# A change to a kernel

A Trainium2 kernel in raw Bass. Each change is traced through the code before it is run; then its result is given, and at the end why.

## The inputs

From the reference program:

~~~python
D_MODEL = 1024
BATCH = 1
SEQ = 256
DEPTH = 2
F32 = jnp.float32
RMS_EPS = 1e-6
NEG = -1e30
N_ATTN_HEADS = 8
ATTN_HEAD_DIM = 64
ATTN_WIDTH = N_ATTN_HEADS * ATTN_HEAD_DIM
REL_BUCKETS = 32
REL_MAX_DIST = 1024
SSD_HEADS = 24
SSD_HEAD_DIM = 64
SSD_INNER = SSD_HEADS * SSD_HEAD_DIM
SSD_GROUPS = 4
SSD_STATE = 128
SSD_CONV = 4
SSD_CHUNK = 128
SSD_XBC = SSD_INNER + 2 * SSD_GROUPS * SSD_STATE
SWA_KV_HEADS = 2
SWA_WINDOW = 128
SWA_BLOCK = 128
GDN_HEADS = 12
GDN_HEAD_DIM = 128
GDN_INNER = GDN_HEADS * GDN_HEAD_DIM
GDN_CONV = 4
GDN_CHUNK = 64
MOBA_BLOCK = 256
MOBA_TOPK = 3
MOBA_QBLOCK = 128
FFN_DIM = 2816
FFN_CONV = 3
MIX_WIDTH = SSD_INNER + ATTN_WIDTH
AB_SIZES = (SSD_INNER, SSD_XBC, SSD_HEADS, ATTN_WIDTH, SWA_KV_HEADS * ATTN_HEAD_DIM, SWA_KV_HEADS * ATTN_HEAD_DIM)
AB_COLS = sum(AB_SIZES)
AB_SPLITS = tuple(int(v) for v in np.cumsum(AB_SIZES)[:-1])
CD_COLS = sum(CD_SIZES)
CD_SPLITS = tuple(int(v) for v in np.cumsum(CD_SIZES)[:-1])
~~~

The reference program's inputs, by name, type and shape:

~~~text
x: float32 [1, 256, 1024]
c: float32 [1, 1024]
rel_bias: float32 [32, 8]
norm_w: float32 [2, 4, 1024]
ada_w: float32 [2, 1024, 6144]
ada_b: float32 [2, 6144]
ab_w_in: float32 [1, 1024, 4888]
ab_w_out: float32 [1, 2048, 1024]
ssd_conv_w: float32 [1, 4, 2560]
ssd_conv_b: float32 [1, 2560]
ssd_dt_bias: float32 [1, 24]
ssd_a_log: float32 [1, 24]
ssd_d: float32 [1, 24]
ssd_norm_w: float32 [1, 1536]
swa_sinks: float32 [1, 8]
cd_w_in: float32 [1, 1024, 7704]
cd_w_out: float32 [1, 2048, 1024]
gdn_conv_w: float32 [1, 4, 4608]
gdn_dt_bias: float32 [1, 12]
gdn_a_log: float32 [1, 12]
gdn_norm_w: float32 [1, 128]
ffn_w_up: float32 [2, 1024, 5632]
ffn_conv_w: float32 [2, 3, 5632]
ffn_conv_b: float32 [2, 5632]
ffn_w_down: float32 [2, 2816, 1024]
~~~

## The kernel

This version passes the check below. Parts that the changes do not touch are left out, as marked.

~~~python
from contextlib import ExitStack
import numpy as np
import concourse.bass as bass
from concourse import mybir
F32 = mybir.dt.float32
F32R = mybir.dt.float32r
ACT = mybir.ActivationFunctionType
ALU = mybir.AluOpType
AX = mybir.AxisListType
ds = bass.ds
P = 128
D_MODEL, SEQ = 1024, 256
# ... lines 13 to 15 left out
SSD_H, SSD_P, SSD_G = 24, 64, 4
HPG = SSD_H // SSD_G
GH, GD, GC = 12, 128, 64
# ... lines 19 to 94 left out
def build(nc, w_dram, ada_dram, x_dram, prm_dram, row_dram, cst_dram, bucket_dram, rel_dram, scratch, gain_scratch, out_dram):
    with ExitStack() as ctx:
        sem = lambda name: ctx.enter_context(nc.semaphore(name))
        cursor = [-(-nc.sbuf_base // 32) * 32]
        def sb(name, shape, dt=F32, at=None):
            size = int(np.prod(shape[1:])) * 4
            off = cursor[0] if at is None else at
            t = nc.alloc_sbuf_tensor_at(name, [P] + list(shape[1:]), dt, offset=off)
            if at is None:
                cursor[0] += -(-size // 32) * 32
            return t
# ... lines 106 to 109 left out
        KB = 1024
# ... lines 111 to 126 left out
        arena = region(78 * KB)
# ... lines 128 to 185 left out
        NS = NB * GH
        v_tok = sb("v_tok", [P, NB, GH, GD], at=arena + 48 * KB)
        k_tok = sb("k_tok", [P, NB, GH, GD], at=arena + 36 * KB)
        attn_t = sb("attn_t", [P, NS, GC], at=arena + 60 * KB)
        state = sb("state", [P, GH, GD], at=arena + 72 * KB)
# ... lines 191 to 195 left out
        block_inv = sb("block_inv", [P, 2, BASE, BASE], at=at_lo)
        block_tmp = sb("block_tmp", [P, 2, BASE, BASE], at=at_lo + 2 * KB)
        block_rows = sb("block_rows", [P, 2, 4, BASE, BASE], at=at_lo + 4 * KB)
        block_cols = sb("block_cols", [P, 2, 4, BASE, BASE], at=at_hi)
        off = sb("off", [P, NS, GC], at=arena + 66 * KB)
        egc = sb("egc", [P, NS, P], at=extra)
# ... lines 202 to 207 stand in the diff
        o_t = sb("o_t", [P, 3, 4, P], at=arena)
        PB = [ctx.enter_context(nc.psum_tensor(f"proj{i}", [P, 512], F32)) for i in range(4)]
        AB = [ctx.enter_context(nc.psum_tensor(f"acc{i}", [P, 512], F32)) for i in range(4)]
        BANKS = PB + AB
        ada_ps = AB[3]
        def C(name, a=0, n=None, p0=0, p1=P):
# ... lines 214 to 216 left out
        acc = lambda k: AB[k // 2][:, (k % 2) * SEQ:(k % 2 + 1) * SEQ]
        y_bank = lambda a, b: AB[2 * b + a]
        tile_at = lambda k: 18 + k if k < 4 else k - 4
        in_landed = [sem(f"in_landed{i}") for i in range(6)]
        ada_early = sem("ada_early")
        ada_mids, ada_late = sem("ada_mids"), sem("ada_late")
        hankel_landed, out_stored = sem("hankel_landed"), sem("out_stored")
        w_landed = [sem(f"w_landed{i}") for i in range(4)]
        ada_landed = [sem(f"ada_landed{i}") for i in range(8)]
        w_rounded, w_split, w_used = sem("w_rounded"), sem("w_split"), sem("w_used")
        ada_rows_mm, ada_copied = sem("ada_rows_mm"), sem("ada_copied")
        ada_terms, ada_added, mods_read = sem("ada_terms"), sem("ada_added"), sem("mods_read")
        dve_step = sem("dve_step")
        prm_turned, prm_ready, c_ready = (sem(n) for n in ("prm_turned", "prm_ready", "c_ready"))
        vec_mm, vec_copied = sem("vec_mm"), sem("vec_copied")
        gain_made, g_turned, g_copied, scratch_stored, g_landed = (sem(n) for n in ("gain_made", "g_turned", "g_copied", "scratch_stored", "g_landed"))
        y_first, y_sqd, y_part, y_root, y_scaled, x_ready = (
            sem(n) for n in ("y_first", "y_sqd", "y_part", "y_root", "y_scaled", "x_ready"))
        x_sq, x_part, x_root, x_diag, x_turned, h_plain, h_scaled, h_rounded, h_ready = (
            sem(n) for n in ("x_sq", "x_part", "x_root", "x_diag", "x_turned", "h_plain", "h_scaled", "h_rounded", "h_ready"))
        d_high, d_rows = sem("ssd_high"), sem("ssd_rows")
        z_silu = sem("z_silu")
        dt_read, conv_first, conv_taps, conv_done = (sem(n) for n in ("dt_read", "conv_first", "conv_taps", "conv_done"))
        copied = sem("copied")
        dt_copied, dt_turned, v0_copied, v0_turned = (sem(n) for n in ("dt_copied", "dt_turned", "v0_copied", "v0_turned"))
        up_first, up_taps, gelu_done, prod_done, g_rounded, g_ready = (
            sem(n) for n in ("up_first", "up_taps", "gelu_done", "prod_done", "g_rounded", "g_ready"))
        s_scored, s_biased, s_max, s_exp, s_norm = (sem(n) for n in ("s_scored", "s_biased", "s_max", "s_exp", "s_norm"))
        s_turned, s_copied, s_out, s_rounded, s_ready = (
            sem(n) for n in ("s_turned", "s_copied", "s_out", "s_rounded", "s_ready"))
        gate_abs, gate_exp, gate_ln, gate_ready = (sem(n) for n in ("gate_abs", "gate_exp", "gate_ln", "gate_ready"))
        d_item_mm, d_item, d_cum_mm, d_cum, d_tail, d_xd = (sem(n) for n in ("ssd_item_mm", "ssd_item", "ssd_cum_mm", "ssd_cum", "ssd_tail", "ssd_xd"))
        d_decay_mm, d_diff, d_shifted, d_decay, d_mmat, d_y_mm, d_y = (
            sem(n) for n in ("ssd_decay_mm", "ssd_diff", "ssd_shifted", "ssd_decay", "ssd_mmat", "ssd_y_mm", "ssd_y"))
        d_gated, d_sq, d_sum, d_root, d_inv, d_spread, d_mix, d_rounded, mix_ready = (
            sem(n) for n in ("ssd_gated", "ssd_sq", "ssd_sum", "ssd_root", "ssd_inv", "ssd_spread", "ssd_mix", "ssd_rounded", "mix_ready"))
        q_sqd, q_summed, q_read, k_sqd, k_root = (
# ... lines 254 to 267 stand in the diff
            sem(n) for n in ("o_sqd", "o_root", "o_scaled", "o_turned", "o_mixed", "o_rounded"))
        o_split = sem("o_split")
        freed = {}
        totals = {}
        for name, (n0, cnt) in PARTS.items():
            key = {"dt": (dt_read, 1), "conv": (conv_taps, 3), "up": (up_taps, 2)}.get(name[:-1], (copied, 1))
            if name[:-1] in ("out", "down"):
                continue
# ... lines 276 to 284 left out
        banks = {n: BANKS[bank_id(n)] for n in freed}
        before = {n: max((m for m in freed if m < n and bank_id(m) == bank_id(n)), default=None) for n in freed}
# ... lines 287 to 309 left out
            return w_hi[:, s], w_lo[:, s], raw[:, n % 4, 4 * a:4 * a + 4]
        def ada_slots(m, count=1):
            if 8 <= m < 16:
                return (ada_first if m < 12 else ada_ssd)[:, m % 4:m % 4 + count], 16
            units_ = next(q for q in ADA_RINGS if m in q)
# ... lines 315 to 321 stand in the diff
        names = {}
        def S(name, a=0, n=48, p0=0, p1=P):
            names.setdefault(name, len(names))
            assert len(names) <= 34
            return small[p0:p1, names[name], a:a + n]
        NORM_AT = {"y_ms": 0, "y_part": 4, "y_rms": 6, "y_inv": 8, "x_ms": 10, "x_rms": 12, "x_inv": 14, "root_table": 16, "x_part": 17}
        M = lambda name, a, n: S("norm", NORM_AT[name] + a, n)
# ... lines 329 to 335 left out
        O_BANK = (AB[3], PB[2])
        Y_BANK = (AB[2], AB[3], PB[2])
# ... lines 338 to 368 left out
        DIFF_ON_DVE = (2, 5, 8, 11)
# ... lines 370 to 372 left out
        def _(sp):
# ... lines 374 to 424 left out
            for half in range(2):
                for m in range(12, 16):
                    sp.dma_start(ada_slots(m)[0][:, :, 4 * half:4 * half + 4].rearrange("p o a b -> p o (a b)"),
                                 ada_dram[:, m:m + 1, 4 * half * P:4 * half * P + 4 * P]).then_inc(ada_late if half else ada_early, 16)
# ... lines 429 to 495 left out
            sp.wait_ge(c_o, 12)
# ... lines 497 to 518 left out
            for q, (b, c) in enumerate(((0, slice(0, D_MODEL)), (1, slice(0, 512)), (1, slice(512, D_MODEL)))):
# ... lines 520 to 523 left out
        def _(pe):
            def mm(out, a, b, start=True, stop=True):
                return pe.matmul(out, a, b, start=start, stop=stop, skip_group_check=True)
            def ada_quad(i):
                def landed():
                    if i in (2, 3):
                        pe.wait_ge((ada_mids, ada_late)[i - 2], 64)
                        return
                    for m in range(4 * i, 4 * i + 4):
                        pe.wait_ge(ada_landed[m % 8], 16 * (m // 8 + 1 - (m >= 16)))
                if i == 3:
                    pe.wait_ge(ada_early, 64)
# ... lines 536 to 542 stand in the diff
                    for j in range(4):
                        last = mm(quad_rows(i)[32 * j:32 * j + 32, :], bc(c_cols[:, k:k + 1], P, 32), ada_slots(4 * i + j)[0][:, 0, k],
                                  k == 0, k == 7)
                last.then_inc(ada_rows_mm, 1)
            def ada_turn(i):
                pe.wait_ge(ada_copied, 13 if i > 10 else i + 1)
                mm((PB[2] if i > 10 else PB[3])[:, ada_column(i):ada_column(i) + 4], ada_rows[:, i % 2], cst[:, CST["ident"]:CST["ident"] + P:32]).then_inc(ada_added, 4)
            def ada_sums(m, bank):
                p = ada_group(m)
                pe.wait_ge(ada_terms, 8 * p + 8)
                for q in range(len(ADA_GROUPS[p])):
                    last = mm(bank[:, m + q:m + q + 1], ada_buffer(p)[:, q], C("ones", 0, 1))
                last.then_inc(ada_added, len(ADA_GROUPS[p]))
            def ada_with(name, k):
                if isinstance(k, int) and (name, k) in ADA_AFTER:
                    m = ADA_AFTER[name, k]
                    ada_sums(m, ADA_BANK[name])
            def project_first(n, norm):
# ... lines 561 to 565 left out
                for t in range(8):
                    if t in (0, 2):
                        turn_x(norm, 1, (2 + t // 2,))
                    for u, last in zip(both, normed_tile(norm, t, both)):
                        if u == n and t % 4 == 3:
                            last.then_inc(w_used, 1)
                last.then_inc(w_used, 2)
            def normed_tile(norm, t, units_):
                a, q = t // 4, t % 4
                pe.wait_ge(h_rounded, 8 * norm + t + 1)
                for u in units_:
                    if q == 0:
                        pe.wait_ge(w_split, 2 * u + a + 1)
                    if u in DT_UNITS:
                        continue
                    hi, lo, _ = w_half(u, a)
                    mm(banks[u][:, 0:SEQ], hi[:, q], h_hi[:, t], t == 0, False)
                    mm(banks[u][:, 0:SEQ], lo[:, q], h_hi[:, t], False, False)
# ... lines 584 to 596 stand in the diff
                for b in range(NB):
                    for part in range(2):
                        t = part * SEQ + b * P
                        last = mm(bank[:, SEQ + DT_W * b:SEQ + DT_W * b + DT_W], dt_rows[0:2 * DT_W, t:t + P],
                                  C("dt_sum", 0, DT_W, 0, 2 * DT_W), part == 0, part == 1)
                last.then_inc(dt_turned, 1)
            def project(name, some=None, done=0):
                n0 = PARTS[name][0]
                def step(k, i, j):
                    if isinstance(k, int) and k < done:
                        return
                    n = n0 + j
                    if name == "up0" and isinstance(k, int) and k == 3:
# ... lines 610 to 613 left out
                    for a in range(2):
# ... lines 615 to 620 left out
                        last.then_inc(w_used, 1)
                        if name == "conv0" and isinstance(k, int) and (k, a) == (2, 0):
                            turn_dt(0)
                    if name == "conv1" and isinstance(k, int) and k == 1:
# ... lines 625 to 631 left out
            def project_values(some):
                n0, cnt = PARTS["v1"]
                for k in some:
# ... lines 635 to 638 left out
                    for a in range(2):
# ... lines 640 to 646 left out
                        last.then_inc(w_used, 1)
                    ada_with("v1", k)
            def accumulate(post, some):
# ... lines 650 to 662 left out
                for k in some:
                    if k == cnt - 2:
                        for b in range(NB):
                            for u in (k, k + 1):
                                if b == 0:
                                    operand(u)
                                for a in range(2):
# ... lines 670 to 672 left out
                                    if b:
                                        last.then_inc(w_used, 1)
# ... lines 675 to 680 left out
                    for a in range(2):
# ... lines 682 to 684 left out
                        last.then_inc(w_used, 1)
# ... lines 686 to 804 left out
            def ssd():
# ... lines 806 to 818 left out
                for m in range(7):
                    bank = item(m)
# ... lines 821 to 827 left out
                for b in range(NB):
                    bank = item(7 + b)
# ... lines 830 to 916 left out
            def decay_sums():
# ... lines 918 to 921 left out
                last.then_inc(g_cum_mm, 1)
# ... lines 923 to 963 left out
            def gdn():
# ... lines 965 to 971 left out
                for lv in range(LEVELS):
                    for m in range(3):
# ... lines 974 to 979 left out
                        stacks(BANKS[m], off, inv, m).then_inc(i_y_mm, 1)
                    for m in range(3):
# ... lines 982 to 984 left out
                        if not lv:
                            stacks(BANKS[3 + m], inv_t, step_y, m).then_inc(i_z_mm, 1)
                        stacks(BANKS[m], step_y, inv_t, m).then_inc(i_zt_mm, 1)
# ... lines 988 to 990 left out
                def states(n):
                    c, g = SCAN[n]
                    if not c:
                        return
                    if n >= 4:
                        pe.wait_ge(c_resid, n)
                    if n >= 6:
# ... lines 998 to 1004 stand in the diff
                def update(n):
                    c, g = SCAN[n]
                    pe.wait_ge(c_vnew, n + 1)
# ... lines 1008 to 1014 stand in the diff
                    last.then_inc(c_u_mm, 1)
                def solve_and_read(n, m):
                    if n < len(SCAN):
                        c, g = SCAN[n]
                        pe.wait_ge(c_resid, n + 1)
                        if n == 1:
                            pe.wait_ge(zeroed, 8)
                        if n >= 2:
                            pe.wait_ge(c_vnew, n - 1)
                    for q in range(4):
                        if n < len(SCAN):
                            h = 4 * g + q
                            rows_ = slice(0, P) if n else row_half(c)
                            last = mm(solved_bank(n)[row_half(c), q * GD:q * GD + GD], inv_t[rows_, c // 2 * GH + h], resid[rows_, c % 2, n % 2, q])
                            if q == 3:
                                last.then_inc(c_tr_mm, 1)
                        if m >= 0:
                            c_, g_ = SCAN[m]
                            h = 4 * g_ + q
                            last = mm(SCAN_O[m % 3][row_half(c_ + 1), q * GD:q * GD + GD], attn_t[:, c_ // 2 * GH + h],
                                      v_new[:, c_ % 2, g_, q], not c_, True)
                            if q == 3:
                                last.then_inc(c_o_mm, 1)
# ... lines 1038 to 1050 left out
                for n, (g, b) in enumerate(OUT_STEPS):
                    pe.wait_ge(o_scaled, n + 1)
                    pe.wait_ge(*((o_mixed, n - 2) if n >= 3 else (c_o, 10 + n)))
                    for q in range(4):
                        last = mm(PB[1 + n % 3][:, q * P:q * P + P], o_tok[:, b, 4 * g + q], C("ident", GC, P))
# ... lines 1056 to 1065 left out
            for v in range(2):
                last = mm((PB[0], AB[0])[v][0:AH, 0:384], rel[0:33, :], bucket[0:33, v, :])
            last.then_inc(vec_mm, 1)
            ada_quad(0)
            pe.wait_ge(vec_copied, 1)
            for b in range(NB):
                turn_x(0, b, range(4))
# ... lines 1073 to 1084 stand in the diff
            project("k0")
            project("v0")
            attention(0)
            ssd()
            accumulate(0, range(4, MIX_T))
            for i in (11, 12):
                ada_quad(i)
# ... lines 1092 to 1094 left out
            for i in (11, 12):
                ada_turn(i)
            project("up0", done=2)
# ... lines 1098 to 1102 left out
            project("conv1", done=1)
# ... lines 1104 to 1141 left out
        def _(act):
            def ada_copy(i):
# ... lines 1144 to 1146 left out
                act.activation(ada_rows[:, i % 2], quad_rows(i), ACT.Copy).then_inc(ada_copied, 1)
            def round_half(n, a, i=0):
# ... lines 1149 to 1152 left out
                if n - 2 in FIRST:
                    act.wait_ge(w_used, 2 * n - 4)
                elif n > EARLY and n not in FIRST:
                    act.wait_ge(w_used, 8 * i + 2 * n + a - 3)
                hi, _, src = w_half(n, a)
                act.activation(hi, src, ACT.Copy).then_inc(w_rounded, 1)
            def stream(name, before=None, after=None, some=None):
                n0, cnt = PARTS[name]
                def step(k, i, j):
# ... lines 1162 to 1182 left out
                    if before is not None:
                        act.wait_ge(w_used, 8 * i + 2 * n + 2)
# ... lines 1185 to 1197 left out
            def conv(layer):
                dst, base = convs[layer], layer * XBC_T
                cnt = (XBC_T, GQ_T)[layer]
                def first(k, i, j, ps):
                    w = prm[:, ds(PRM[f"conv{layer}_w"] + 3 * cnt + k, 1)]
                    b = prm[:, ds(PRM["conv0_b"] + k, 1)] if layer == 0 else 0.0
                    act.activation(dst[:, ds(k, 1), :], one(ps), ACT.Identity, bias=b, scale=w).then_inc(conv_first, 1)
# ... lines 1205 to 1209 left out
            def up(layer):
                base = 2 * FT * layer
                def first(k, i, j, ps):
                    half, s = j % 2, j // 2 % 2
# ... lines 1214 to 1217 left out
                def finish(k, i, j):
                    s = j // 2 % 2
                    pair = 2 * i + j // 2
# ... lines 1221 to 1235 left out
            def post_norm(post):
                end = 2 * sum(PARTS[POSTS[post]])
                def square(a, b):
                    act.activation(y_junk[:, b, a], y_bank(a, b)[:, :], ACT.Square, scale=D_MODEL ** -0.5,
                                   accum_out=M("y_ms", 2 * a + b, 1)).then_inc(y_sqd, 1)
# ... lines 1241 to 1289 left out
            def attention(layer):
# ... lines 1291 to 1299 left out
                for h in range(AH):
                    if layer and h == 4:
                        act.wait_ge(s_max, 3)
                    act.activation(scores[:, h, 0:SEQ], scores[:, h, 0:SEQ], ACT.Exp, bias=S("neg_max", h, 1),
                                   accum_out=S("prob_sum", h, 1)).then_inc(s_exp, 1)
                    act.activation(scores[:, h, SEQ:384], scores[:, h, SEQ:384], ACT.Exp, bias=S("neg_max", 8 + h, 1),
                                   accum_out=S("prob_sum", 8 + h, 1)).then_inc(s_exp, 1)
# ... lines 1307 to 1312 left out
                if layer == 0:
                    act.activation(S("sink_exp", 0, 16), S("sink_exp", 0, 16), ACT.Exp).then_inc(s_exp, 1)
# ... lines 1315 to 1320 left out
                for h in range(AH):
# ... lines 1322 to 1324 left out
                    act.activation(probs_t[:, h % 4], AB[h % 3][:, 0:384], ACT.Copy).then_inc(s_copied, 1)
# ... lines 1326 to 1336 left out
            def attention_out(layer, t):
                act.wait_ge(s_out, AH * layer + 2 * t + 2)
                act.activation(a_hi[:, 18 + t], O_BANK[t % 2][:, 0:SEQ], ACT.Copy).then_inc(s_rounded, 1)
            def gate_exps(layer):
                n = 48 if layer == 0 else 24
                heads = (SSD_H, GH)[layer]
                act.preload_act_table_set("natural_log_exp_and_others")
                act.wait_ge(gate_abs, layer + 1)
                act.activation(S("e", 0, n), S("abs", 0, n), ACT.Exp, scale=-1.0).then_inc(gate_exp, 1)
                act.activation(S("a", 0, heads), rows[:, ROW[f"a_log{layer}"]:ROW[f"a_log{layer}"] + heads], ACT.Exp).then_inc(gate_exp, 1)
                act.activation(S("be", 0, 24), S("bx", 0, 24), ACT.Exp, scale=-1.0).then_inc(gate_exp, 1)
# ... lines 1348 to 1351 left out
            def copy_z(k, i, j, ps):
                act.activation(zs[:, k], ps, ACT.Copy).then_inc(copied, 1)
# ... lines 1354 to 1359 left out
            def ssd():
                flat = lambda ap: ap.rearrange("p a b -> p (a b)")
                def item(m, dst, width=512):
                    act.wait_ge(d_item_mm, m + 1)
                    act.activation(dst, AB[m % 4][:, 0:width], ACT.Copy).then_inc(d_item, 1)
                for m in range(6):
                    item(m, xs_tok[:, m // 3, 512 * (m % 3):512 * (m % 3) + 512])
                    if m == 2:
                        act.wait_ge(d_cum, 1)
                        act.activation(S("tail", 0, 24), S("tail", 0, 24), ACT.Exp).then_inc(d_tail, 1)
                item(6, flat(b_tok[:, :, :]))
                act.activation(cum_t[0:64].rearrange("p a b -> p (a b)"), PB[2][0:64, P:3 * P], ACT.Copy).then_inc(d_high, 1)
# ... lines 1372 to 1378 left out
                for n in range(12):
# ... lines 1380 to 1394 left out
                    act.activation(flat(lmat[:, n % 2]), flat(lmat[:, n % 2]), ACT.Exp,
                                   scale=1.0 if n in DIFF_ON_DVE else -1.0).then_inc(d_decay, 1)
# ... lines 1397 to 1401 left out
                for g in range(SSD_G):
                    act.wait_ge(d_gated, g + 1)
                    act.activation(y_sq[:, g], y_ssd[:, 3 * g:3 * g + 3], ACT.Square).then_inc(d_sq, 1)
# ... lines 1405 to 1408 left out
                act.activation(group_rms[:, :], PB[2][:, 0:256], ACT.Sqrt, bias=EPS, scale=1.0 / 384).then_inc(d_root, 1)
                for g in range(SSD_G):
                    stream("out0", some=(2 + g,))
                    act.wait_ge(d_mix, g + 1)
                    act.activation(a_hi[:, 3 * g:3 * g + 3], y_mix[:, 3 * g:3 * g + 3], ACT.Copy).then_inc(d_rounded, 1)
            def square(n):
                if n >= 3:
                    act.wait_ge(q_summed, n - 2)
                act.activation(q_sq[:, n % 3], conv1[:, 2 * n:2 * n + 2], ACT.Square).then_inc(q_sqd, 1)
            def key_squares(n):
# ... lines 1419 to 1421 left out
                for q in range(4):
                    act.activation(k_junk[:, q], AB[n % 4][:, q * P:q * P + P], ACT.Square,
                                   accum_out=S("k_sum", 4 * n + q, 1)).then_inc(k_sqd, 1)
            def key_root():
                act.wait_ge(k_sqd, 24)
# ... lines 1427 to 1435 stand in the diff
                act.activation(flat(egc[:, 4 * n:4 * n + 4]), AB[n % 4][:, :], ACT.Exp)
                d_ = flat(dec[:, 4 * n:4 * n + 4])
                act.activation(d_, d_, ACT.Exp).then_inc(g_decay, 1)
            def gdn():
                flat = lambda ap: ap.rearrange("p a b -> p (a b)")
# ... lines 1441 to 1443 left out
                for q in range(2):
                    r = slice(32 * q, 32 * q + 32)
                    act.activation(block_rows[r, :, q], block_inv[r], ACT.Copy).then_inc(b_moved, 1)
                for q in range(2):
                    r = slice(32 * q, 32 * q + 32)
                    act.activation(block_cols[r, :, q], block_inv[r].rearrange("p j r c -> p j c r"), ACT.Copy).then_inc(b_moved, 1)
                stream("z1", z_to_silu, some=(5,))
                for u, bank in enumerate(BLOCK_BANKS[0:4]):
                    act.wait_ge(b_mm, u + 2)
                    act.activation(block_dst(inv, u), block_src(bank), ACT.Copy).then_inc(b_moved, 1)
                stream("z1", z_to_silu, some=(6,))
                for lv in range(LEVELS):
                    for m in range(3):
                        s8 = slice(8 * m, 8 * m + 8)
                        act.wait_ge(i_y_mm, 3 * lv + m + 1)
                        act.activation(flat(step_y[:, s8]), BANKS[m][:, :], ACT.Copy).then_inc(i_y, 1)
                    for m in range(3):
                        if (lv, m) in Z_WITH:
                            stream("z1", z_to_silu, some=(Z_WITH[lv, m],))
                stream("z1", z_to_silu, some=(11,))
                def root(b):
                    act.wait_ge(o_ms, b + 1)
                    act.activation(S("o_rms", 12 * b, 12), S("o_rms", 12 * b, 12), ACT.Sqrt).then_inc(o_root, 1)
# ... lines 1467 to 1482 stand in the diff
                        stream("out1", some=(n - 2,))
                    act.wait_ge(o_mixed, n + 1)
                    act.activation(a_hi[:, 4 * g:4 * g + 4, b * P:b * P + P], o_t[:, n % 3], ACT.Copy).then_inc(o_rounded, 1)
            def key0(k, i, j, ps):
                for kv in range(2):
                    for half in range(2):
                        last = act.activation(att_k[half * AD:half * AD + AD, kv], ps[kv * AD:kv * AD + AD], ACT.Copy)
                last.then_inc(copied, 1)
            def values(k, i, j, ps):
                act.activation(v_rows[:, :], ps, ACT.Copy).then_inc(v0_copied, 1)
            def turned_values():
                act.wait_ge(v0_turned, 1)
                act.activation(att_v[:, :, 0:P], banks[PARTS["v0"][0]][:, SEQ:2 * SEQ].rearrange("p (b c) -> p b c", b=NB),
                               ACT.Copy).then_inc(copied, 1)
            def mixer(layer):
                stream(f"dt{layer}", lambda k, i, j, ps: act.activation(dt_rows[0:2 * DT_W, :], banks[DT_UNITS[layer]][0:2 * DT_W, :], ACT.Copy).then_inc(dt_copied, 1))
                conv(layer)
                query = lambda k, i, j, ps: act.activation(att_q[:, j], backwards(ps), ACT.Copy, scale=AD ** -0.5).then_inc(copied, 1)
# ... lines 1501 to 1503 left out
                else:
                    act.wait_ge(conv_done, XBC_T + GQ_T)
                    keys = copy_unit(ACT.Copy, lambda k: att_k[:, k])
# ... lines 1507 to 1565 left out
        def _(dve):
# ... lines 1567 to 1579 left out
            def ada_term(m, k, i=0):
# ... lines 1581 to 1589 left out
                else:
                    dve.wait_ge(ada_terms, 8 * p + k + 8 * i)
                    dve.scalar_tensor_tensor(dst, w, c_, dst, ALU.mult, ALU.add).then_inc(ada_terms, 1)
            def stream(name, work=None, after=None, some=None):
                n0, cnt = PARTS[name]
                def step(k, i, j):
# ... lines 1596 to 1628 left out
                    if name == "down1" and isinstance(k, int) and k == 3:
# ... lines 1630 to 1640 left out
            def taps(dst, w, ps, width, done, base, between):
                for s in range(1, width):
                    if s > 1 and between:
                        between.pop(0)()
                    if s > 1:
                        dve.wait_ge(done, base + s - 1)
                    dve.scalar_tensor_tensor(dst(slice(s, SEQ)), ps(slice(0, SEQ - s)), w(width - 1 - s), dst(slice(s, SEQ)),
                                             ALU.mult, ALU.add).then_inc(done, 1)
            def read_dt(layer):
                heads = (SSD_H, GH)[layer]
                dve.wait_ge(dt_turned, layer + 1)
                dve.wait_ge(in_landed[3], 16)
                v = banks[PARTS[f"dt{layer}"][0]][:, SEQ:SEQ + 48].rearrange("p (b c) -> p b c", b=NB)
                two = lambda t: S(t, 0, 2 * heads).rearrange("p (a b) -> p a b", a=2)
                r0 = ROW[f"dt_bias{layer}"]
                b_ = bc(rows[:, r0:r0 + heads].rearrange("p (a b) -> p a b", a=1), P, 2, heads)
                if layer:
                    link(dve.tensor_copy(two("bx"), v[:, :, 0:heads]))
                dve.tensor_tensor(two("dtx"), v[:, :, layer * heads:(layer + 1) * heads], b_, ALU.add).then_inc(dt_read, 1)
# ... lines 1660 to 1670 stand in the diff
            def up(layer):
                base = 2 * FT * layer
                def work(k, i, j, ps, halves):
                    half, s = j % 2, j // 2 % 2
                    y = (yv if half else yg)[:, s]
                    col = half * FT + 2 * i + j // 2
# ... lines 1677 to 1679 left out
                    if half:
# ... lines 1681 to 1684 left out
                def after(k, i, j):
                    if j % 2:
                        pair = 2 * i + j // 2
                        dve.wait_ge(g_rounded, FT * layer + pair + 1)
                        dve.tensor_tensor(a_lo[:, ds(pair, 1), :], prod[:, j // 2 % 2:j // 2 % 2 + 1],
                                          a_hi[:, ds(pair, 1), :].bitcast(F32), ALU.subtract).then_inc(g_ready, 1)
                stream(f"up{layer}", work, after)
            def read_mods(a, b, bank):
                dve.wait_ge(ada_added, b)
                m = mods[:, :, :, :].rearrange("p l s k -> p (l s k)")
                dve.tensor_tensor(m[:, a:b], bank[:, a:b], prm[:, PRM["ada_b"] + a:PRM["ada_b"] + b], ALU.add).then_inc(mods_read, 1)
            def first_mods(half):
                k = slice(4 * half, 4 * half + 4)
                two = lambda ap: ap.rearrange("p (s k) -> p s k", s=2)[:, :, k]
                dve.wait_ge(ada_added, 8 * half + 8)
                dve.tensor_tensor(mods[:, 0, 0:2, k], two(PB[3][:, 0:16]), two(prm[:, PRM["ada_b"]:PRM["ada_b"] + 16]), ALU.add).then_inc(mods_read, 1)
                dve.wait_ge(mods_read, half + 1)
                dve.scalar_tensor_tensor(gain[:, 0, 0, k], mods[:, 0, 1, k], 1.0, prm[:, PRM["norm"] + 4 * half:PRM["norm"] + 4 * half + 4],
                                         ALU.add, ALU.mult).then_inc(gain_made, 1)
# ... lines 1704 to 1722 left out
            def post_norm(post):
                def scaled(a, b):
                    dve.tensor_tensor(yn[:, b, a], y_bank(a, b)[:, :], G_ROWS[post][:, a], ALU.mult).then_inc(y_scaled, 1)
                def add(b):
# ... lines 1727 to 1729 left out
                    for c in (slice(0, D_MODEL),) if b == 0 else (slice(0, 512), slice(512, D_MODEL)):
                        dve.scalar_tensor_tensor(x[:, b, c], yn[:, b].rearrange("p a c -> p (a c)")[:, c], M("y_inv", b, 1), x[:, b, c],
                                                 ALU.mult, ALU.add).then_inc(x_ready, 1)
                dve.wait_ge(g_landed, 16 * post + 16)
                for b in range(NB):
                    dve.wait_ge(y_sqd, 4 * post + 2 * b + 1)
                    scaled(0, b)
                    dve.tensor_scalar(M("y_part", b, 1), M("y_ms", b, 1), EPS_COL, None, ALU.add).then_inc(y_part, 1)
# ... lines 1738 to 1742 left out
                if post < 3:
                    unit_x(post + 1, 0)
                    dve.wait_ge(x_ready, 3 * post + 3)
                    dve.tensor_tensor_reduce(x_junk[:, 1, 512:D_MODEL], x[:, 1, 512:D_MODEL], x[:, 1, 512:D_MODEL], 1.0 / D_MODEL, EPS_COL,
                                             ALU.mult, ALU.add, M("x_part", 0, 1)).then_inc(x_part, 1)
# ... lines 1748 to 1751 left out
            def pre_norm(norm, first_unit):
# ... lines 1753 to 1757 left out
                def plain(k):
                    dve.wait_ge(x_turned, 4 * norm + k // 2 + 1)
                    dve.tensor_scalar(yr[:, k], acc(k), gain[:, layer, 2 * which, k:k + 1], mods[:, layer, 3 * which, k:k + 1],
                                      ALU.mult, ALU.add).then_inc(h_scaled, 1)
# ... lines 1762 to 1777 left out
            def attention(layer):
                n8 = AH * layer
                heads = lambda ap, half: ap.rearrange("p (a b) -> p a b", a=2)[:, :, 4 * half:4 * half + 4]
                dve.wait_ge(hankel_landed, 16 * (layer + 1))
                for h in range(AH):
# ... lines 1783 to 1787 left out
                    if layer and h % 4 == 3:
                        dve.wait_ge(s_biased, 2 * (n8 + h + 1))
                        dve.tensor_scalar(heads(S("neg_max", 0, 16), h // 4), heads(S("max", 0, 16), h // 4), -1.0, None, ALU.mult).then_inc(s_max, 1)
# ... lines 1791 to 1839 left out
            def gates(layer):
                n, heads = (48, SSD_H) if layer == 0 else (24, GH)
# ... lines 1842 to 1844 left out
                dve.tensor_scalar(S("be1", 0, 24), S("be", 0, 24), 1.0, None, ALU.add).then_inc(gate_ln, 1)
# ... lines 1846 to 1856 left out
            def ssd():
# ... lines 1858 to 1860 left out
                dve.tensor_tensor(S("tail", 0, 24), PB[2][:, 48:72], S("cum", 0, 24), ALU.subtract).then_inc(d_cum, 1)
                for b in range(NB):
                    heads = xs_tok[:, b].rearrange("p (h d) -> p h d", h=24)
# ... lines 1864 to 1866 left out
                    if b == 0:
                        dve.wait_ge(d_tail, 1)
                        dve.wait_ge(ada_rows_mm, 9)
                        dve.tensor_tensor(xd[:, :].rearrange("p (h d) -> p h d", h=24), xs_tok[:, 0].rearrange("p (h d) -> p h d", h=24),
                                          bc(S("tail", 0, 24).rearrange("p (h d) -> p h d", d=1), P, 24, 64), ALU.mult).then_inc(d_xd, 1)
# ... lines 1872 to 1946 left out
            three = lambda bank: bank[:, :].rearrange("p (a d) -> p a d", a=8)
            def decay_sums():
                dve.wait_ge(g_cum_mm, 1)
                link(dve.tensor_copy(S("cum", 0, 24), PB[2][:, 0:24]))
                for j in range(2):
# ... lines 1952 to 1958 stand in the diff
                                  stack(S("tail", 4 * n, 4), GD), ALU.mult).then_inc(k_copied, 1)
            def scaled_beta():
                dve.wait_ge(k_sqd, 24)
                link(dve.tensor_scalar(S("k_inv", 0, 24), S("k_sum", 0, 24), EPS_COL, None, ALU.add))
                link(dve.reciprocal(S("k_inv", 0, 24), S("k_inv", 0, 24)))
                link(dve.tensor_tensor(S("beta", 0, 24), S("beta", 0, 24), S("k_inv", 0, 24), ALU.mult))
            def value_tiles(n):
                dve.wait_ge(k_root, 1)
                dve.wait_ge(v_turned, n + 1)
                b, h = 4 * n // GH, 4 * n % GH
                dve.tensor_tensor(v_tok[:, b, h:h + 4], AB[(n + 2) % 4][:, :].rearrange("p (a d) -> p a d", a=4),
                                  stack(S("k_len", 4 * n, 4), GD), ALU.mult).then_inc(v_copied, 1)
            def decays(n):
                keep = bc(C("keep_chunk", 0, GC).rearrange("p (a d) -> p a d", a=1), P, 4, GC)
                dve.wait_ge(g_decay_mm, n + 1)
                ps = AB[n % 4][:, :].rearrange("p (a d) -> p a d", a=4)
                for j in range(2):
                    r = slice(j * GC, j * GC + GC)
# ... lines 1977 to 1979 left out
            def query_lengths():
                dve.wait_ge(q_summed, 6)
                dve.tensor_scalar(S("o_eps", 0, 24), PB[3][:, 96:120], EPS_COL, EPS_COL * GD, ALU.add, ALU.mult).then_inc(q_read, 1)
            def invert_blocks(first, end):
                m_ = BANKS[0][:, :].rearrange("p (r j c) -> p j r c", r=BASE, j=2)
                dve.wait_ge(b_mm, 1)
                dve.wait_ge(zeroed, 3)
                for k in range(first, end):
                    below, cols = slice(k + 1, BASE), slice(0, k + 1)
# ... lines 1989 to 2014 left out
            def gdn():
                def scale_chunks(first, b):
                    t = conv1[:, first:first + GH, b * P:b * P + P]
                    dve.tensor_tensor(t, t, egc[:, b * GH:b * GH + GH], ALU.mult).then_inc(g_scaled, 1)
# ... lines 2019 to 2029 left out
                for lv in range(LEVELS):
                    for m in range(3):
# ... lines 2032 to 2034 left out
                        else:
                            dve.wait_ge(i_z_mm, m + 1)
                            dve.tensor_tensor(inv[:, s8], inv[:, s8], three(BANKS[3 + m]), ALU.subtract)
                        dve.wait_ge(i_zt_mm, 3 * lv + m + 1)
                        dve.tensor_tensor(inv_t[:, s8], inv_t[:, s8], three(BANKS[m]), ALU.subtract).then_inc(i_inv, 1)
                        if not lv:
                            stream("z1", some=(7 + m,))
                    if not lv:
                        scale_chunks(GH, 1)
                        scale_chunks(0, 1)
                def residual(n):
                    c, g = SCAN[n]
                    b, r = c // 2, slice((c % 2) * GC, (c % 2) * GC + GC)
                    if c == 0:
                        if n >= 2:
                            dve.wait_ge(c_tr_mm, n - 1)
                        dve.tensor_copy(resid[r, 0, n % 2], v_tok[r, b, 4 * g:4 * g + 4]).then_inc(c_resid, 1)
                    else:
                        dve.wait_ge(c_ks_mm, n - 2)
                        dve.tensor_tensor(resid[r, c % 2, n % 2], v_tok[r, b, 4 * g:4 * g + 4],
                                          BANKS[0][r, :].rearrange("p (a d) -> p a d", a=4), ALU.subtract).then_inc(c_resid, 1)
                def values(n):
                    c, g = SCAN[n]
                    b, r = c // 2, slice((c % 2) * GC, (c % 2) * GC + GC)
                    dve.wait_ge(c_tr_mm, n + 1)
                    dve.tensor_tensor(v_new[r, c % 2, g], solved_bank(n)[r, :].rearrange("p (a d) -> p a d", a=4),
                                      stack(S("beta", b * GH + 4 * g, 4, r.start, r.stop), GD), ALU.mult).then_inc(c_vnew, 1)
                def states(n):
# ... lines 2063 to 2085 stand in the diff
                    dve.wait_ge(o_root, b + 1)
                    link(dve.reciprocal(S("o_inv", 12 * b, 12), S("o_rms", 12 * b, 12)))
                    dve.wait_ge(c_o, 6 * b + 6)
                for n in range(2, len(SCAN) + 2):
                    values(n - 2)
                    if n < len(SCAN):
# ... lines 2092 to 2097 left out
                def o_rest(n):
                    g, b = OUT_STEPS[n]
                    dve.wait_ge(o_rounded, n + 1)
                    t = slice(b * P, b * P + P)
# ... lines 2102 to 2106 left out
                def scale(n):
                    g, b = OUT_STEPS[n]
                    o = o_tok[:, b, 4 * g:4 * g + 4]
                    dve.tensor_tensor(o, o, stack(S("o_inv", b * GH + 4 * g, 4), GD), ALU.mult).then_inc(o_scaled, 1)
# ... lines 2111 to 2262 left out
        both = np.stack([unit_columns(w, 0, FT), unit_columns(w, FT * P, FT)], axis=2)
# ... lines 2264 to 2291 left out
~~~

## The check

Each version is built for the chip and then run in the instruction-level simulator with its race detector on. The run must end, and the outputs must be finite and agree with the reference within bounds. A version can fail by a data race, a semaphore race, a deadlock, NaN or inf, wrong values, a read of memory that it has not written, or a refusal by the build. The simulator fills memory that was never written with NaN and refuses most reads of bytes that still belong to an earlier tile. The race detector takes semaphore waits and drains, with what follows from them, as order. Queue order serves between TensorE's matmuls and transposes, except in the row-tile case below; on another engine it does not order a compute instruction's write after an earlier compute instruction's read, whatever the distance. It also counts as data races, when nothing orders them, two engines on one PSUM bank and 32-partition quadrant, reads included; two matmuls from different row tiles of one tiling mode into one bank and quadrant; and two Pool instructions in which different Q7 cores both read or both write the same 16 partitions, the cores being counted from each operand's start partition. A wait on an engine's compute instruction covers its earlier compute instructions. Most reads of SBUF or PSUM bytes last written under another tensor's name are refused, padding included.

## Change 1, to the kernel above

~~~diff
--- before.py
+++ after.py
@@ -202,6 +202,7 @@
         q_sq = sb("q_sq", [P, 3, 2, SEQ], at=at_hi + 8 * KB)
         k_junk = sb("k_junk", [P, 4, GD], at=at_hi)
         resid = sb("resid", [P, 2, 2, 4, GD], at=at_hi)
+        decayed = sb("decayed", [P, GH, GD], at=arena + 66 * KB)
         v_new = sb("v_new", [P, 2, 3, 4, GD], at=at_lo)
         o_tok = sb("o_tok", [P, NB, GH, GD], at=extra)
         o_sq = sb("o_sq", [P, 3, 4, GD], at=at_hi + 8 * KB)
@@ -254,14 +255,14 @@
             sem(n) for n in ("q_sqd", "q_summed", "q_read", "k_sqd", "k_root"))
         b_mm, b_solved, b_moved = sem("block_mm"), sem("block_solved"), sem("block_moved")
         v_turned, v_copied, k_turned, k_copied = (sem(n) for n in ("v_turned", "v_copied", "k_turned", "k_copied"))
-        g_cum_mm, g_cum, g_tail, g_tot = (sem(n) for n in ("gdn_cum_mm", "gdn_cum", "gdn_tail", "gdn_total"))
+        g_cum_mm, g_cum, g_factor = (sem(n) for n in ("gdn_cum_mm", "gdn_cum", "gdn_factor"))
         g_decay_mm, g_diff, g_decay, g_gram_mm, g_gram = (
             sem(n) for n in ("gdn_decay_mm", "gdn_diff", "gdn_decay", "gdn_gram_mm", "gdn_gram"))
         i_off, i_y_mm, i_y, i_z_mm, i_zt_mm, i_inv = (
             sem(n) for n in ("inv_off", "inv_y_mm", "inv_y", "inv_z_mm", "inv_zt_mm", "inv_done"))
         g_scaled = sem("gdn_scaled")
-        c_ks_mm, c_resid, c_tr_mm, c_vnew, c_o_mm, c_o, c_u_mm, c_state = (
-            sem(n) for n in ("scan_ks_mm", "scan_resid", "scan_tr_mm", "scan_vnew", "scan_o_mm", "scan_o", "scan_u_mm", "scan_state"))
+        c_ks_mm, c_resid, c_tr_mm, c_vnew, c_o_mm, c_o, c_u_mm, c_state, c_decayed = (
+            sem(n) for n in ("scan_ks_mm", "scan_resid", "scan_tr_mm", "scan_vnew", "scan_o_mm", "scan_o", "scan_u_mm", "scan_state", "scan_decayed"))
         o_ms = sem("o_ms")
         zeroed = sem("zeroed")
         o_sqd, o_root, o_scaled, o_turned, o_mixed, o_rounded = (
@@ -315,7 +316,7 @@
             size = ADA_RINGS[units_]
             ring = ada_long if size == 8 else ada_out1 if size == 6 else ada_ssd if units_[0] == 36 else ada_mid if m in ADA_MID else ada_first
             return ring[:, m % size:m % size + count], size
-        quad_rows = lambda i: (PB[2 - i % 2] if i < 2 else PB[3] if i < 4 else PB[2] if i > 10 else PB[3] if i > 6 else PB[2] if i == 5 else AB[3])[:, P * (i % 2 + 1):P * (i % 2 + 2)]
+        quad_rows = lambda i: (PB[3] if i == 3 else PB[2 - i % 2] if i < 4 else PB[2] if i > 10 else PB[3] if i > 6 else PB[2] if i == 5 else AB[3])[:, P * (i % 2 + 1):P * (i % 2 + 2)]
         ada_column = lambda i: (0, 8, 4, 12)[i] if i < 4 else 4 * i
         ada_buffer = lambda p: (ada_pairs if 72 <= ADA_GROUPS[p][0] < 92 else ada_sum)[:, p % 2]
         ada_group = lambda m: next(p for p, q in enumerate(ADA_GROUPS) if m in q)
@@ -536,7 +537,7 @@
                 else:
                     landed()
                 if i >= 2:
-                    pe.wait_ge(ada_copied, 3 if i == 3 else i - 1)
+                    pe.wait_ge(ada_copied, i - 1)
                 for k in range(8):
                     if i == 3 and k == 4:
                         landed()
@@ -584,13 +585,17 @@
                 pe.wait_ge(h_ready, 8 * norm + t + 1)
                 return [mm(banks[u][0:2 * DT_W, :], dt_w[DT_UNITS.index(u)][:, t], h[:, :, t], t == 0, t == 7) if u in DT_UNITS else
                         mm(banks[u][:, 0:SEQ], w_half(u, a)[0][:, q], h_lo[:, t], False, t == 7) for u in units_]
-            def project_start(a):
-                for t in range(4 * a, 4 * a + 4):
+            def project_start():
+                pe.wait_ge(ada_copied, 3)
+                for t in range(8):
                     done = normed_tile(0, t, range(3))
-                done[0].then_inc(w_used, 1)
-                if a:
-                    done[1].then_inc(w_used, 2)
-                    done[2].then_inc(w_used, 2)
+                    if t == 0:
+                        ada_turn(2)
+                        ada_turn(3)
+                    if t % 4 == 3:
+                        done[0].then_inc(w_used, 1)
+                done[1].then_inc(w_used, 2)
+                done[2].then_inc(w_used, 2)
             def turn_dt(layer):
                 bank = banks[PARTS[f"dt{layer}"][0]]
                 pe.wait_ge(dt_copied, layer + 1)
@@ -998,7 +1003,8 @@
                         pe.wait_ge(c_o, n - 5)
                     for q in range(4):
                         h = 4 * g + q
-                        pe.wait_ge(c_state, 4 * (3 * (c - 1) + g) + (q + 1 if c > 1 else 4))
+                        if q % 2 == 0:
+                            pe.wait_ge(c_state, 2 * (n - 3) + q // 2 + 1)
                         last = mm(BANKS[0][row_half(c), q * GD:q * GD + GD], conv1[:, 12 + h, c * GC:c * GC + GC], state[:, h])
                         mm(SCAN_O[n % 3][row_half(c + 1), q * GD:q * GD + GD], conv1[:, h, c * GC:c * GC + GC], state[:, h], q == 0, False)
                     last.then_inc(c_ks_mm, 1)
@@ -1008,7 +1014,7 @@
                     if c == 3:
                         return
                     if n >= 2:
-                        pe.wait_ge(c_state, 4 * n - 4)
+                        pe.wait_ge(c_state, 2 * n - 2)
                     for q in range(4):
                         for e in range(2):
                             last = mm(BANKS[6 + n % 2][row_half(e), q * GD:q * GD + GD], k_tok[:, c // 2, 4 * g + q, e * GC:e * GC + GC], v_new[:, c % 2, g, q])
@@ -1073,12 +1079,10 @@
             ada_quad(1)
             ada_turn(0)
             ada_turn(1)
-            project_start(0)
+            ada_quad(2)
             pe.wait_ge(mods_read, 1)
-            for i in (2, 3):
-                ada_quad(i)
-                ada_turn(i)
-            project_start(1)
+            ada_quad(3)
+            project_start()
             project("conv0", done=2)
             pe.wait_ge(in_landed[5], 16)
             project("q0")
@@ -1427,9 +1431,9 @@
                 act.activation(S("k_len", 0, 24), S("k_sum", 0, 24), ACT.Sqrt, bias=EPS).then_inc(k_root, 1)
             def tails():
                 act.wait_ge(g_cum, 1)
-                act.activation(S("tail", 0, 24), S("tail", 0, 24), ACT.Exp).then_inc(g_tail, 1)
+                act.activation(S("tail", 0, 24), S("tail", 0, 24), ACT.Exp).then_inc(g_factor, 1)
                 for j in range(2):
-                    act.activation(S(f"tot{j}", 0, 24), S(f"tot{j}", 0, 24), ACT.Exp).then_inc(g_tot, 1)
+                    act.activation(S(f"tot{j}", 0, 24), S(f"tot{j}", 0, 24), ACT.Exp).then_inc(g_factor, 1)
             def decays(n):
                 flat = lambda ap: ap.rearrange("p a b -> p (a b)")
                 act.wait_ge(g_diff, n + 1)
@@ -1467,16 +1471,26 @@
                 act.activation(M("root_table", 0, 1), EPS, ACT.Sqrt)
                 for n, (c, g) in enumerate(SCAN):
                     b, r, bank = c // 2, row_half(c + 1), SCAN_O[n % 3]
+                    if c < 2:
+                        act.wait_ge(c_state, 2 * n + 2)
+                        for q in range(4):
+                            h = 4 * g + q
+                            last = act.activation(decayed[:, h], state[:, h], ACT.Copy,
+                                                  scale=S(f"tot{(c + 1) % 2}", (c + 1) // 2 * GH + h, 1))
+                        last.then_inc(c_decayed, 1)
                     if n == 9:
                         root(0)
                     act.wait_ge(c_o_mm, n + 1)
-                    if n >= 6:
-                        act.wait_ge(o_sqd, 4 * n - 20)
-                    for q in range(4):
-                        act.activation(o_sq[r, g, q], bank[r, q * GD:q * GD + GD], ACT.Square,
-                                       accum_out=S("o_rms", b * GH + 4 * g + q, 1, r.start, r.stop)).then_inc(o_sqd, 1)
                     act.activation(o_tok[r, b, 4 * g:4 * g + 4], bank[r, :].rearrange("p (a d) -> p a d", a=4),
                                    ACT.Copy).then_inc(c_o, 1)
+                    if c % 2 == 0:
+                        continue
+                    act.wait_ge(c_o, n + 1)
+                    if b:
+                        act.wait_ge(o_sqd, 4 * g + 4)
+                    for q in range(4):
+                        act.activation(o_sq[:, g, q], o_tok[:, b, 4 * g + q], ACT.Square,
+                                       accum_out=S("o_rms", b * GH + 4 * g + q, 1)).then_inc(o_sqd, 1)
                 root(1)
                 for n, (g, b) in enumerate(OUT_STEPS):
                     if n in (2, 3):
@@ -1660,11 +1674,14 @@
             def conv(layer):
                 dst, base, cnt = convs[layer], layer * XBC_T, (XBC_T, GQ_T)[layer]
                 def work(k, i, j, ps, halves):
+                    if layer == 0 and isinstance(k, int) and k == 1:
+                        read_dt(0)
                     dve.wait_ge(conv_first, base + k + 1)
                     taps(lambda t: dst[:, ds(k, 1), t], lambda tap: prm[:, ds(PRM[f"conv{layer}_w"] + tap * cnt + k, 1)],
                          lambda t: one(ps[:, t]), 4, conv_taps, 3 * (base + k), halves)
                     if isinstance(k, int) and k == 1:
-                        read_dt(layer)
+                        if layer:
+                            read_dt(layer)
                         dve.wait_ge(dt_read, layer + 1)
                         gate_sides(layer)
                 stream(f"conv{layer}", work)
@@ -1952,7 +1969,7 @@
                     dve.tensor_copy(S(f"tot{j}", 0, 24), PB[2][:, 48 + 24 * j:72 + 24 * j])
                 dve.tensor_tensor(S("tail", 0, 24), PB[2][:, 24:48], S("cum", 0, 24), ALU.subtract).then_inc(g_cum, 1)
             def keys(n):
-                dve.wait_ge(g_tail, 1)
+                dve.wait_ge(g_factor, 1)
                 dve.wait_ge(k_sqd, 4 * n + 4)
                 b, h = 4 * n // GH, 4 * n % GH
                 dve.tensor_tensor(k_tok[:, b, h:h + 4], AB[n % 4][:, :].rearrange("p (a d) -> p a d", a=4),
@@ -2063,23 +2080,24 @@
                     c, g = SCAN[n]
                     if c == 3:
                         return
-                    b, j = c // 2, c % 2
+                    added = BANKS[6 + n % 2][:, :].rearrange("p (a d) -> p a d", a=4)
                     dve.wait_ge(c_u_mm, n + 1)
-                    if c == 0:
-                        dve.tensor_copy(state[:, 4 * g:4 * g + 4], BANKS[6 + n % 2][:, :].rearrange("p (a d) -> p a d", a=4)).then_inc(c_state, 4)
-                        return
-                    for q in range(4):
-                        h = 4 * g + q
-                        dve.scalar_tensor_tensor(state[:, h], state[:, h], S(f"tot{j}", b * GH + h, 1),
-                                                        BANKS[6 + n % 2][:, q * GD:q * GD + GD], ALU.mult, ALU.add).then_inc(c_state, 1)
-                dve.wait_ge(g_tot, 2)
+                    if c:
+                        dve.wait_ge(c_decayed, n - 2)
+                    for half in range(2):
+                        heads, pair = slice(4 * g + 2 * half, 4 * g + 2 * half + 2), added[:, 2 * half:2 * half + 2]
+                        if c == 0:
+                            dve.tensor_copy(state[:, heads], pair).then_inc(c_state, 1)
+                        else:
+                            dve.tensor_tensor(state[:, heads], decayed[:, heads], pair, ALU.add).then_inc(c_state, 1)
+                dve.wait_ge(g_factor, 3)
                 dve.wait_ge(zeroed, 6)
                 residual(0)
                 residual(1)
                 stream("z1", some=(10,))
                 stream("z1", some=(11,))
                 def mean_squares(b):
-                    dve.wait_ge(o_sqd, 24 * b + 24)
+                    dve.wait_ge(o_sqd, 12 * b + 12)
                     dve.scalar_tensor_tensor(S("o_rms", 12 * b, 12), S("o_rms", 12 * b, 12), 1.0 / GD, S("o_eps", 12 * b, 12),
                                              ALU.mult, ALU.add).then_inc(o_ms, 1)
                 def inverse_roots(b):
~~~

### Trace

1. Hunks, in order.
 - `decayed` is placed at arena+66 KB.
 - `g_tail` and `g_tot` merge into `g_factor`; `c_decayed` is added.
 - `quad_rows(2)` moves from PB[3] to PB[2].
 - `ada_quad(3)` waits `ada_copied` 2, not 3.
 - `project_start` becomes one loop with turns 2 and 3 after tile 0, and waits `ada_copied` 3 first.
 - PE `states` and `update` use new `c_state` counts.
 - The PE main order becomes quad 2, `mods_read` wait, quad 3, `project_start()`.
 - ACT `tails` uses `g_factor`.
 - The ACT scan writes `decayed` and squares from `o_tok`.
 - DVE `read_dt(0)` moves before the k=1 taps.
 - DVE `keys`, `states` and `mean_squares` get new waits.

2. `decayed`: 12·128·4 = 6144 bytes, arena+66 to +72 KB, next to `state` at +72. `off` has the same 6144 bytes. Are its reads finished? PE reads `off` in the inversion levels. ACT writes `decayed` only after `c_state` 2n+2, which follows `c_u_mm` from later PE matmuls. Those complete after the earlier ones, so this closes. Each head of `decayed` is written before DVE reads it under that name.

3. `g_factor`: ACT raises it for tail (1), tot0 (2) and tot1 (3). `keys` waits for 1, which only the first of these can meet, since ScalarE is strict FIFO. DVE waits for 3 before the scan. ACT's later use of `tot` as scale follows `c_state`, itself raised after that DVE wait. This is ordered.

4. `c_state`: each `states(n)` now adds 2.
 - PE n=3: q=0 waits 1, q=2 waits 2, the halves of n=0. n=7 waits 9 and 10, which is `states(4)`. n=11 waits 17 and 18, `states(8)`, the last one.
 - `update(2)` waits 2, so `states(0)` has read BANKS[6]. `update(8)` waits 14, which is `states(6)`. Both are right.

5. `decayed` exchange: ACT at n=0 waits `c_state` 2 and copies heads 0 to 3 with `tot1`, index h. DVE at n=3 (c=1) waits `c_decayed` 1 and adds. The old factor for c=1 was `tot1`, b=0, so it matches. For n=3, ACT uses `tot0` index 12+h, as old c=2 did. For n=5, ACT waits 12 and DVE n=8 waits `c_decayed` 6. Is rewriting `decayed` at n=3 safe? ACT's wait for 8 covers DVE's reads in `states(3)`. Is overwriting `state` safe? `c_decayed` covers ACT's reads and `c_u_mm` covers PE's. The DVE add has one PSUM input, which is legal.

6. Squares: at n=3, `c_o` 4 is awaited, covering both row halves of `o_tok` (n=0 and n=3). `o_sqd` gains 12 per b, so `mean_squares(0)` waits 12 and b=1 waits 24. The rewrite of `o_sq` slot g waits 4g+4. Does DVE scale `o_tok` while ACT squares it? `inverse_roots` waits `o_root`, after the squares on ACT. The exact DVE place of `mean_squares(0)` is in left-out lines; nothing printed gives a cycle.

7. `read_dt(0)` moves before the k=1 taps and waits `dt_turned` 1, issued by PE after conv0 (2,0). Does that half need a split made inside the same DVE taps? The `halves` schedule is left out. The reuse wait `2 * n + a - 3` shows a two-unit ring, but does not show which split is popped there. No deadlock is shown.

8. Early quads. The banks are quad 0 PB[2] columns 128:256, quad 1 PB[1] 256:384, quad 2 PB[2] 128:256, quad 3 PB[3] 256:384. Quad 2 waits `ada_copied` 1, so the copy of quad 0 is finished. Quad 3 waits `mods_read` 1, so DVE's `first_mods(0)` read of PB[3] is finished. The projection waits `ada_copied` 3, so quad 2 has been copied out of PB[2] before units there overwrite it. These close.

9. The turns. `ada_turn(2)` runs `pe.wait_ge(ada_copied, 13 if i > 10 else i + 1)`, a wait for 3, then writes PB[3] columns 4:8 on all 128 partitions. Quad 3 was issued before it and has raised `ada_rows_mm` to 4. ACT's fourth `ada_copy` reads `quad_rows(3)`, PB[3] columns 256:384, and raises `ada_copied` to 4 only on completion. Does anything put that read before turn 2? The wait for 3 covers only the copy of quad 2. The columns are disjoint, but the Trainium skill's PSUM page makes bank and quadrant the unit of collision, and both are shared.

10. Could tile 0's waits cover the copy of quad 3? Tile 0 waits `h_rounded` 1, `w_split` 1, 3 and 5, and `h_ready` 1. In the passing version `project_start(0)` consumed those same events before PE issued quad 2. Hence none of them can follow the copies of quads 2 or 3 in an engine's stream, or that version would have deadlocked. The diff changes no ACT or DVE line in that part, so they still do not depend on those copies. They do not order the copy of quad 3.

11. Could the copy of quad 3 instead be held until after turn 2? Two or three lines of `ada_copy` are left out. What they need is quad 3's rows (`ada_rows_mm` 4) and slot 1 of `ada_rows` free, which turn 1 releases. Formerly turn 2 preceded quad 3 on PE, so the row count alone implied it. Now quad 3 precedes turn 2, and the count no longer does. No printed line supplies the missing order. A stricter hidden wait would close it, but none is shown.

12. Turn 3 waits `ada_copied` 4 and is safe itself. `first_mods(1)` needs `ada_added` 16, from both turns after tile 0, before tiles 4 to 7, so no cycle arises. `w_used` still receives 1, 1, 2, 2.

13. Weighing: the scan rewrite closes on its counts. The early reorder leaves a TensorE write of PB[3] in `ada_turn(2)` unordered with ScalarE's copy of quad 3 from the same bank and quadrants. It comes near the start, and the detector should report it on any schedule. The hidden `halves` order is a weaker, later deadlock risk. The forecast is a data race on PB[3].

Verdict before the run: it fails with a data race (chance of passing: 17 in 100).

### Result

The version failed with a data race.

~~~text
PsumBankConflict: PSUM bank conflict (core 0): Activation READ(proj3) and the earlier PE WRITE(proj3) both use PSUM bank 3, partitions 0-31, and nothing orders them: the earlier instruction is PE instruction #163 and engine Activation is only synchronized with PE instructions through #155.
Prior Instruction I-1124 :  PE Matmult out=[dt.float32@proj3_set+4:[[512, 128], [1, 4]]] in=[dt.float32@cst_54_set:[[1381, 128], [32, 4]], dt.float32@ada_rows_63_set:[[256, 128], [1, 128]]] start_tensor_calc=True stop_tensor_calc=True tile_size=(128, 128) tile_position=(0, 0)  update:S[ada_added]+=4
Current Instruction I-6366 : ACT Activation wait:S[ada_added]>=8 out=[dt.float32@ada_rows_63_set+128:[[256, 128], [1, 128]]] in=[dt.float32@proj3_set+256:[[512, 128], [1, 128]], 0, 1, 0] func=ActivationFunctionType.Copy  update:S[ada_copied]++1
~~~

## Trying a fix

Step 9 names it: I-1124, PE #163, is `ada_turn(2)` writing `proj3` at column 4, while I-6366 is ScalarE's quad-3 copy at column 256, synchronized only through PE #155. Turn 2 must wait for `ada_copied` 4; waiting inside the turn lets tile 0 proceed first.

~~~diff
--- before.py
+++ after.py
@@ -547,5 +547,5 @@
                 last.then_inc(ada_rows_mm, 1)
             def ada_turn(i):
-                pe.wait_ge(ada_copied, 13 if i > 10 else i + 1)
+                pe.wait_ge(ada_copied, 13 if i > 10 else 4 if i == 2 else i + 1)
                 mm((PB[2] if i > 10 else PB[3])[:, ada_column(i):ada_column(i) + 4], ada_rows[:, i % 2], cst[:, CST["ident"]:CST["ident"] + P:32]).then_inc(ada_added, 4)
             def ada_sums(m, bank):
~~~

The fourth `ada_copied` increment completes ScalarE's read of PB[3] before turn 2 writes there. I-6366 shows a wait for `ada_added` 8, already supplied by turns 0 and 1, and turn 3 needed count 4 next anyway, so no cycle appears. The remaining risk is a later fault in left-out DVE lines, mainly the place of `mean_squares(0)` or the earlier `read_dt(0)`. The printed scan counts close, which favours passing. Chance of passing: 85 in 100.

The patched version passed the check.

The pass confirms that `ada_copied` 4 before turn 2 closes the PB[3] race, with no deadlock or later fault in the simulator; the patched version was not run on a chip. The patch cures the fault and keeps every hunk of the change. It gives up only turn 2's chance to run before copy 3 ends. The first wait of `project_start` could be raised to 4 instead, holding tile 0 too. No hunk was proven alone.

## Why change 1 failed

The rule is bank and quadrant, whatever the address; it comes from the check and from the Trainium skill's PSUM page. Before the change PE issued turn 2 ahead of quad 3's matmuls, so ScalarE's wait for those rows also covered the turn's write.

On a chip. The fault may show there too, depending on timing: `ada_copied` 3 releases PE before tile 0, and tile 0's matmuls run before turn 2, but nothing makes copy 3 finish in that time. The PSUM page measured a TensorE write overlapping a ScalarE read as `PSUM_COLLISION`, with wrong data mostly read.

The trace in hindsight. Step 9 decided it, and steps 10 and 11 looked for another ordering and found none. These three hold.

Step 11 rested on left-out lines of `ada_copy`; the message's wait for `ada_added` 8 agrees with its reading that turn 1 releases the slot. Steps 6 and 7 left the place of `mean_squares(0)` and the order of `halves` open. The patched version keeps both unchanged and passed, so no deadlock or race arises there in the simulator.

To carry over. When a PE write is moved behind a later matmul group, recheck every read and write by another engine that was ordered after the write only by waiting for that group: count its waits again for the same PSUM bank and quadrant, even where the columns are disjoint.
